# A change to a kernel

A Trainium2 kernel in Tile for eight cores. Each change is traced through the code before it is run; then its result is given, and at the end why.

## The inputs

From the reference program:

~~~python
D_MODEL = 1024
BATCH = 1
SEQ = 256
DEPTH = 1
HEAD_DIM = 128
H_DELTA = D_MODEL // HEAD_DIM
DK_DELTA = HEAD_DIM
DV_DELTA = HEAD_DIM
CONV_WIDTH = 4
CHUNK = 64
H_DIFF = D_MODEL // HEAD_DIM
DH_DIFF = HEAD_DIM // 2
DV_DIFF = HEAD_DIM
Q_BLOCK = 128
N_BUCKETS = 32
MAX_DISTANCE = 128
N_EXPERTS = 32
TOP_K = 4
D_FF = D_MODEL
SWIGLU_LIMIT = 7.0
SWIGLU_ALPHA = 1.702
EXPERT_BLOCK = 256
EPS = 1e-6
W_DELTA_QK = H_DELTA * DK_DELTA
W_DELTA_V = H_DELTA * DV_DELTA
W_DIFF_QK = H_DIFF * 2 * DH_DIFF
W_DIFF_V = H_DIFF * DV_DIFF
CONV_CH = 2 * W_DELTA_QK + W_DELTA_V
IN_SPLITS = (W_DELTA_QK, W_DELTA_QK, W_DELTA_V, W_DELTA_V, H_DELTA, H_DELTA,
             W_DIFF_QK, W_DIFF_QK, W_DIFF_V, D_MODEL, D_MODEL)
D_IN = sum(IN_SPLITS)
kernel_name = 'hybrid_gdn_diffattn_moe_block'
_drawn_inputs = setup_float32
def setup_float32(seed: int = 0) -> dict:
    key = jax.random.key(0)
    ks = jax.random.split(key, 24)
    def nrm(k, shape, scale):
        return scale * jax.random.normal(k, shape, jnp.float32)
    dt = jnp.exp(jax.random.uniform(ks[5], (DEPTH, H_DELTA), jnp.float32, math.log(1e-3), math.log(1e-1)))
    return {
        'x': nrm(ks[0], (BATCH, SEQ, D_MODEL), 1.0),
        'g_mix': 1.0 + nrm(ks[1], (DEPTH, D_MODEL), 0.02),
        'w_in': nrm(ks[2], (DEPTH, D_MODEL, D_IN), D_MODEL ** -0.5),
        'b_gate': nrm(ks[3], (DEPTH, 2, D_MODEL), 0.1),
        'conv_w': nrm(ks[4], (DEPTH, CONV_WIDTH, CONV_CH), CONV_WIDTH ** -0.5),
        'a_log': jnp.log(jax.random.uniform(ks[6], (DEPTH, H_DELTA), jnp.float32, 1.0, 16.0)),
        'dt_bias': dt + jnp.log(-jnp.expm1(-dt)),
        'g_delta_out': 1.0 + nrm(ks[7], (DEPTH, DV_DELTA), 0.02),
        'q_norm': 1.0 + nrm(ks[8], (DEPTH, DH_DIFF), 0.02),
        'k_norm': 1.0 + nrm(ks[9], (DEPTH, DH_DIFF), 0.02),
        'lambda_q1': nrm(ks[10], (DEPTH, DH_DIFF), 0.1),
        'lambda_k1': nrm(ks[11], (DEPTH, DH_DIFF), 0.1),
        'lambda_q2': nrm(ks[12], (DEPTH, DH_DIFF), 0.1),
        'lambda_k2': nrm(ks[13], (DEPTH, DH_DIFF), 0.1),
        'g_subln': 1.0 + nrm(ks[14], (DEPTH, DV_DIFF), 0.02),
        'rel_bias': nrm(ks[15], (N_BUCKETS, H_DIFF), 0.5),
        'w_o': nrm(ks[16], (DEPTH, D_MODEL, D_MODEL), D_MODEL ** -0.5),
        'g_ffn': 1.0 + nrm(ks[17], (DEPTH, D_MODEL), 0.02),
        'w_router': nrm(ks[18], (DEPTH, D_MODEL, N_EXPERTS), D_MODEL ** -0.5),
        'b_router': nrm(ks[19], (DEPTH, N_EXPERTS), 0.01),
        'w_up': nrm(ks[20], (DEPTH, N_EXPERTS, D_MODEL, 2 * D_FF), D_MODEL ** -0.5),
        'b_up': nrm(ks[21], (DEPTH, N_EXPERTS, 2 * D_FF), 0.02),
        'w_down': nrm(ks[22], (DEPTH, N_EXPERTS, D_FF, D_MODEL), D_FF ** -0.5),
        'b_down': nrm(ks[23], (DEPTH, N_EXPERTS, D_MODEL), 0.02),
    }
def setup_float32(seed=0):
    import zlib
    import numpy as np
    out = dict(_drawn_inputs(seed))
    spreads = {}
    factors = {'lambda_q1': 5.385, 'b_up': 5.65, 'b_down': 6.483, 'g_delta_out': 3.145}
    for name, (base, spread) in spreads.items():
        noise = np.random.default_rng([zlib.crc32(name.encode()), seed]).standard_normal(out[name].shape)
        drawn = base * np.exp(spread * noise) if base else spread * noise
        out[name] = __import__('jax').numpy.asarray(drawn.astype(out[name].dtype))
    for name, factor in factors.items():
        out[name] = (out[name] * factor).astype(out[name].dtype)
    return out
def setup_inputs():
    return {k: jnp.asarray(v).astype(jnp.bfloat16) for k, v in setup_float32(0).items()}
~~~

## The kernel

This version passes the check below. Parts that the changes do not touch are left out, as marked.

~~~python
from contextlib import ExitStack
import numpy as np
import ml_dtypes
import concourse.bass as bass
from concourse import mybir
BF = mybir.dt.bfloat16
HF = mybir.dt.float16
F32 = mybir.dt.float32
A = mybir.AluOpType
ACT = mybir.ActivationFunctionType
AX = mybir.AxisListType
ET = mybir.EngineType
EPS = 1e-6
ALL = [list(range(8))]
SEQ = ["m", "d", "m", "m", "b", "f", "d", "m", "b", "f", "d", "m", "f", "d", "m", "m", "r", "f", "f", "f",
 "mqfl", "mqfl", "mqvfgl", "mvqfgl", "mvqfgl", "mvqfg", "mvqfg", "mvqfgg", "mvqfgg", "mvqfgg", "mvqfgg", "mvqfg", "mfg", "mf", "f",
 "mf", "mf", "f", "m"]
CAP = 64
GATE = 23
NWARM = 11
def input_shard_spec():
    a = ("core_a", "core_b", "hbm")
    return {
        "w_up": (None, a, None, None),
        "w_down": (None, a, None, None),
        "b_up": (None, a, None),
        "b_down": (None, a, None),
        "w_o": (None, a, None),
        "a_log": (None, a),
        "dt_bias": (None, a),
        "rel_bias": (None, a),
    }
def _pack(cols):
    off, o = {}, 0
    for k, v in cols.items():
        off[k] = (o, o + v.shape[1])
        o += v.shape[1]
    return np.concatenate([np.asarray(v, np.float32) for v in cols.values()], 1).astype(np.float16), off
def _consts():
    i = np.arange(128)
    j, q = i[:, None], i[None, :]
    keep, mixc = {}, {}
    keep["ones"] = np.ones((128, 128))
    keep["su"] = (j < q).astype(np.float32)
    keep["sel16"] = (j % 16 == np.arange(16)[None, :]).astype(np.float32)
    for t in range(2):
        keep[f"selr{t}"] = (t * 16 + j % 16 == np.arange(32)[None, :]).astype(np.float32)
    keep["iota"] = np.broadcast_to(np.arange(1, CAP + 1)[None, :], (128, CAP))
    mixc["J"] = np.eye(128)[::-1]
    for n, s in enumerate([1, 2, 4, 8]):
        mixc[f"m{n}"] = -((j // (2 * s) == q // (2 * s)) & (j % (2 * s) < s) & (q % (2 * s) >= s)).astype(np.float32)
    mixc["tri"] = (j <= q).astype(np.float32)
    n = np.arange(256)
    nf = np.maximum(n, 1).astype(np.float32)
    large = 16 + (np.log(nf / np.float32(16)) / np.float32(np.log(8.0)) * np.float32(16)).astype(np.int32)
    bucket = np.where(n < 16, n, np.minimum(large, 31))
    oh = np.zeros((32, 384), np.float32)
    for m in range(256):
        oh[bucket[255 - m], m] = 1
    s4 = np.zeros((4, 4, CAP), np.float32)
    for k in range(4):
        s4[k, k, :] = 1
    bf = ml_dtypes.bfloat16
    return _pack(keep), _pack(mixc), oh.astype(bf), s4.reshape(4, 4 * CAP).astype(bf), np.eye(128).astype(np.float16)
def kernel(tc, ins, outs):
    nc = tc.nc
    V, S, T, G, SP = nc.vector, nc.scalar, nc.tensor, nc.gpsimd, nc.sync
    out = outs[0]
    (ck, koff), (cm, moff), coh, cs4, cid = _consts()
    h_k = nc.inline_tensor(ck, name="cst_k")
    h_m = nc.inline_tensor(cm, name="cst_m")
    h_oh = nc.inline_tensor(coh, name="cst_oh")
    h_s4 = nc.inline_tensor(cs4, name="cst_s4")
    h_id = nc.inline_tensor(cid, name="cst_id")
    def dep(a, b):
        tc.add_manual_dep(
            a.ins, b.ins.name,
            mybir.DependencyInfo(mybir.DependencyClass.Sync, mybir.DependencyReason.DATA), reason="order")
    with ExitStack() as st:
        cp = st.enter_context(tc.sbuf_pool(name="cp", bufs=1))
        wp = st.enter_context(tc.sbuf_pool(name="wp", bufs=28))
        cur = [cp]
        ps = st.enter_context(tc.psum_pool(name="ps", bufs=1))
        def sb(shape, dt, name, tag=None, bufs=None):
            return cur[0].tile(shape, dt, name=name, tag=tag or name, bufs=bufs)
        def x4(shape, dt, name):
            return cp.tile(shape, dt, name=name, tag="x4", bufs=2)
        def big(shape, dt, name):
            return wp.tile(shape, dt, name=name, tag="w")
        def bank(shape, dt, name, tag="b", bufs=8):
            return ps.tile(shape, dt, name=name, tag=tag, bufs=bufs)
        CK = sb([128, ck.shape[1]], HF, "CK")
        ident = sb([128, 128], HF, "ident")
        identb = sb([128, 128], BF, "identb")
        xo = sb([32, 1024], BF, "xo")
        bup = sb([128, 2048], BF, "bup")
        bdn = sb([4, 1024], BF, "bdn")
        s4 = sb([128, 4, CAP], BF, "s4")
        rowT = sb([128, 40], F32, "rowT")
        hgf = sb([128, 8, 128], F32, "hgf")
        hgb = hgf[:].rearrange("p a f -> p (a f)").bitcast(BF).rearrange("p (q t f) -> p q t f", q=4, t=2)
        hgw = sb([128, 2, 32], F32, "hgw")
        x2r = sb([128, 256], F32, "x2r")
        hrowf = sb([128, 128], F32, "hrowf")
        hrow = hrowf[:].bitcast(BF)
        wrow = sb([32, 32], F32, "wrow")
        wrg = sb([128, 8, 32], F32, "wrg")
        wr = sb([128, 8, 32], BF, "wr")
        epsT = sb([128, 1], F32, "epsT")
        gfk = sb([128, 8], BF, "gfk")
        ones = sb([128, 128], HF, "ones")
        br = sb([32, 32], BF, "br")
        mst = ExitStack()
        cur[0] = mst.enter_context(tc.sbuf_pool(name="mx", bufs=1))
        def ckc(n):
            a, b = koff[n]
            return CK[:, a:b]
        nm_ = cm.shape[1]
        CM = sb([128, nm_ + 5 * 128], HF, "CM")
        for n, o in (("tri1", 0), ("bd", 1), ("m4", 2), ("m5", 3), ("m6", 4)):
            moff[n] = (nm_ + o * 128, nm_ + o * 128 + 128)
        def cc(n):
            a, b = moff[n]
            return CM[:, a:b]
        def build_masks():
            G.memset(cc("tri1"), 1.0)
            G.memset(CM[:, nm_ + 128:], 0.0)
            for n, w, v in (("bd", 64, 1.0), ("m6", 64, -1.0), ("m5", 32, -1.0), ("m4", 16, -1.0)):
                for p in range(0, 128, 64 if n == "bd" else 2 * w):
                    c = moff[n][0] + p + (0 if n == "bd" else w)
                    G.memset(CM[p:p + w, c:c + w], v)
        triw = CM[:, moff["tri"][0]:moff["tri"][0] + 256]
        x_sb = x4([128, 2, 1024], BF, "x_sb")
        rows = sb([8, 128], BF, "rows")
        for t in range(2):
            SP.dma_start(out=x_sb[:, t, :], in_=ins["x"][0, t * 128:(t + 1) * 128, :])
        S.dma_start(out=ident[:], in_=h_id[:])
        S.dma_start(out=rows[0:8, :], in_=ins["g_mix"].rearrange("o (k c) -> (o k) c", k=8))
        pid = nc.partition_id()
        rowsB = sb([14, 128], BF, "rowsB")
        wib = [big([128, 2, 8, 128], BF, f"wi{i}") for i in range(5)]
        wi = [wib[i // 2][:, i % 2] for i in range(9)]
        offs = [1024, 0, 2048, 5136, 4112, 6160, 3072, 7184, 8208]
        w3 = ins["w_in"][0].rearrange("(k p) c -> p k c", p=128)
        wba = sb([128, 8, 16], BF, "wba")
        cw = ins["conv_w"][0]
        chain = []
        def load_wi(i):
            d = SP.dma_start(out=wi[i], in_=w3[:, :, bass.ds(pid * 128 + offs[i], 128)])
            if len(chain) >= 3:
                dep(d, chain[-3])
            chain.append(d)
        rowsC = sb([12, 128], BF, "rowsC")
        adt = sb([128, 2], BF, "adt")
        lmb = sb([1, 4, 64], BF, "lmb")
        rb = sb([32, 1], BF, "rb")
        oh = sb([32, 384], BF, "oh")
        wo = sb([128, 1024], BF, "wo")
        S.preload_act_table_set("natural_log_exp_and_others")
        load_wi(0)
        for g in (1, 0, 2):
            G.dma_start(out=rowsC[4 * g:4 + 4 * g, :], in_=cw[:, bass.ds(pid * 128 + g * 1024, 128)])
        SP.dma_start(out=wba[:], in_=w3[:, :, 4096:4112])
        G.dma_start(out=adt[:, 0:1], in_=ins["a_log"][:, :].partition_broadcast(128)[:, 0, :])
        G.dma_start(out=adt[:, 1:2], in_=ins["dt_bias"][:, :].partition_broadcast(128)[:, 0, :])
        SP.dma_start(out=CM[:, 0:nm_], in_=h_m[:])
        build_masks()
        G.dma_start(out=rb[:], in_=ins["rel_bias"][:, :])
        load_wi(3)
        G.dma_start(out=oh[:], in_=h_oh[:])
        for i, n in enumerate(["q_norm", "k_norm"]):
            for m in range(2):
                G.dma_start(out=rowsB[8 + i:9 + i, m * 64:(m + 1) * 64], in_=ins[n][:, :])
        V.memset(bup[:], 0.0)
        V.memset(s4[:], 0.0)
        load_wi(4)
        SP.dma_start(out=rowsB[10:12, :], in_=ins["b_gate"][0, :, bass.ds(pid * 128, 128)])
        SP.dma_start(out=rowsB[12:13, :], in_=ins["g_delta_out"][:, :])
        load_wi(1)
        SP.dma_start(out=rowsB[13:14, :], in_=ins["g_subln"][:, :])
        SP.dma_start(out=rowsB[0:8, :], in_=ins["g_ffn"].rearrange("o (k c) -> (o k) c", k=8))
        load_wi(2)
        load_wi(5)
        for i, n in enumerate(["lambda_q1", "lambda_q2", "lambda_k1", "lambda_k2"]):
            (G if i % 2 else SP).dma_start(out=lmb[:, i, :], in_=ins[n][:, :])
        load_wi(6)
        SP.dma_start(out=wr[:], in_=ins["w_router"][0].rearrange("(p k) e -> p k e", k=8))
        load_wi(7)
        for t in range(2):
            SP.dma_start(out=xo[t * 16:(t + 1) * 16, :], in_=ins["x"][0, bass.ds(pid * 16 + t * 128, 16), :])
        load_wi(8)
        SP.dma_start(out=gfk[:], in_=ins["g_ffn"].rearrange("o (p k) -> (o p) k", k=8))
        SP.dma_start(out=CK[:], in_=h_k[:])
        d = SP.dma_start(out=wo[:], in_=ins["w_o"][0])
        dep(d, chain[-3])
        chain.append(d)
        SP.dma_start(out=br[:], in_=ins["b_router"][:, :].partition_broadcast(32)[:, 0, :])
        SP.dma_start(out=bup[0:4, :], in_=ins["b_up"][0])
        SP.dma_start(out=bdn[:], in_=ins["b_down"][0])
        SP.dma_start(out=s4[0:4].rearrange("k a c -> k (a c)"), in_=h_s4[:])
        sh = {}
        wu = [[[None] * 2 for _ in range(4)] for _ in range(4)]
        wd = [[None] * 4 for _ in range(4)]
        def wpiece(shape, name, i):
            if i < 28 or i >= 36:
                return wp.tile(shape, BF, name=name, tag="w")
            return sh["wp2"].tile(shape, BF, name=name, tag="w2")
        def bulk(e, cuts=()):
            n = 12 * e
            src = ins["w_up"][0, e].rearrange("(h k p) c -> h p k c", p=128, k=4)
            for pr in range(2):
                for kh in range(2):
                    for b in range(2):
                        c = pr * 2 + b
                        if n in cuts:
                            yield
                        w = wpiece([128, 4, 512], f"wu{e}_{c}_{kh}", n)
                        n += 1
                        d = SP.dma_start(out=w[:], in_=src[kh][:, :, c * 512:(c + 1) * 512])
                        dep(d, chain[-3])
                        chain.append(d)
                        wu[e][c][kh] = w
            for c in range(4):
                if n in cuts:
                    yield
                w = wpiece([128, 2, 1024], f"wd{e}_{c}", n)
                n += 1
                d = SP.dma_start(out=w[:], in_=ins["w_down"][0, e, c * 256:(c + 1) * 256, :].rearrange("(k p) c -> p k c", p=128))
                dep(d, chain[-3])
                chain.append(d)
                wd[e][c] = w
        def bulk_all(e):
            for _ in bulk(e):
                pass
        bulk_all(0)
        b2 = bulk(1, cuts=(GATE,))
        next(b2)
        onesf = sb([128, 128], F32, "onesf")
        xpad = sb([128, 3, 260], HF, "xpad")
        dg = sb([128, 12, 128], HF, "dg")
        qkg = sb([128, 2], F32, "qkg")
        gs8 = sb([128, 1], F32, "gs8")
        hT = x4([128, 8, 256], HF, "hT")
        ss = sb([128, 2], F32, "ss")
        rs = sb([128, 2], F32, "rs")
        rsd = sb([128, 2, 128], F32, "rsd")
        rsb = sb([128, 256], F32, "rsb")
        jk = sb([128, 1024], BF, "jk", tag="f2", bufs=3)
        idf = sb([128, 128], F32, "idf")
        G1 = sb([128, 256], F32, "G1")
        G2 = sb([128, 256], F32, "G2")
        def f1(name, bufs=5):
            return sb([128, 256], F32, name, tag="f1", bufs=bufs)
        def sig_steps(o, z):
            S.activation(o, z, ACT.Exp, scale=-1.0)
            yield
            S.activation(o, o, ACT.Ln, bias=1.0)
            S.activation(o, o, ACT.Exp, scale=-1.0)
            yield
        def sig(o, z):
            for _ in sig_steps(o, z):
                pass
        def rsq(dst, src, scale):
            S.activation(dst, src, ACT.Ln, bias=epsT[:, 0:1], scale=scale)
            S.activation(dst, dst, ACT.Exp, scale=-0.5)
        def proj(dst, i):
            for k in range(8):
                T.matmul(dst, lhsT=wi[i][:, k, :], rhs=hT[:, k, :], start=(k == 0), stop=(k == 7))
                if k == 3:
                    yield
        def conv(g):
            pc = bank([128, 256], F32, f"pc{g}")
            for j in range(4):
                T.matmul(pc[:], lhsT=dg[:, g * 4 + j, :], rhs=xpad[:, g, j:j + 256], start=(j == 0), stop=(j == 3))
            return pc
        def ev(c, dst, src):
            if c == 0:
                V.tensor_copy(dst, src)
            else:
                S.copy(dst, src)
        def main():
            V.memset(epsT[:], EPS)
            V.memset(onesf[:], 1.0)
            V.memset(xpad[:, :, 0:3], 0.0)
            V.memset(ones[:], 1.0)
            V.tensor_copy(identb[:], ident[:])
            V.tensor_copy(idf[:], ident[:])
            pr = bank([128, 8], BF, "pr")
            T.transpose(out=pr[:], in_=rows[:], identity=identb[0:8, 0:8])
            V.tensor_copy(rowT[:, 0:8], pr[:])
            pT = [bank([128, 2, 256], BF, f"pT{kk}") for kk in range(4)]
            for t in range(2):
                for k in range(8):
                    T.transpose(out=pT[k // 2][:, k % 2, t * 128:(t + 1) * 128], in_=x_sb[:, t, k * 128:(k + 1) * 128], identity=identb[:])
            for t in range(2):
                S.activation(jk[:], x_sb[:, t, :], ACT.Square, accum_out=ss[:, t:t + 1])
            rsq(rs[:], ss[:], 1.0 / 1024)
            for k in range(2):
                V.tensor_scalar(hT[:, k, :], pT[k // 2][:, k % 2, :], rowT[:, k:k + 1], None, A.mult)
            for t in range(2):
                V.tensor_scalar(rsd[:, t, :], idf[:], rs[:, t:t + 1], None, A.mult)
            for k in (2, 3, 4):
                V.tensor_scalar(hT[:, k, :], pT[k // 2][:, k % 2, :], rowT[:, k:k + 1], None, A.mult)
            for k in (5, 6, 7):
                S.activation(hT[:, k, :], pT[k // 2][:, k % 2, :], ACT.Copy, scale=rowT[:, k:k + 1])
            pj = bank([128, 256], F32, "pjk")
            prC = bank([128, 12], BF, "prC")
            prs = bank([128, 256], F32, "prs")
            for k in range(8):
                T.matmul(pj[:], lhsT=wi[0][:, k, :], rhs=hT[:, k, :], start=(k == 0), stop=(k == 7))
                if k == 3:
                    T.transpose(out=prC[:], in_=rowsC[:], identity=identb[0:12, 0:12])
                    V.tensor_copy(rowT[:, 8:20], prC[:])
                    for j in (4, 5, 6, 7):
                        V.tensor_scalar(dg[:, j, :], ident[:], rowT[:, 8 + j:9 + j], None, A.mult)
                    for j in (0, 1, 2, 3, 8, 9, 10, 11):
                        G.tensor_scalar(dg[:, j, :], ident[:], rowT[:, 8 + j:9 + j], None, A.mult)
                if k == 5:
                    T.matmul(prs[:], lhsT=onesf[:], rhs=rsd[:].rearrange("p a b -> p (a b)"), start=True, stop=True)
            S.copy(rsb[:], prs[:])
            V.tensor_tensor(xpad[:, 1, 3:259], pj[:], rsb[:], A.mult)
            yield
            pc = conv(1)
            yield
            zk = f1("zk")
            V.tensor_scalar(zk[:], pc[:], -40.0, None, A.max)
            th = f1("thk")
            sig(th[:], zk[:])
            yield
# ... lines 330 to 346 left out
            E = sh["E"]
            AT = sb([128, 3, 128], HF, "AT")
# ... lines 349 to 365 left out
            for n in range(1, 7):
                IP = [None, None]
# ... lines 368 to 387 left out
            BT = sb([128, 128], HF, "BT")
# ... lines 389 to 422 left out
        def decay():
# ... lines 424 to 461 left out
            E = sb([128, 3, 128], F32, "E")
# ... lines 463 to 471 left out
        def qch():
# ... lines 473 to 501 left out
            QKT = sb([128, 3, 128], HF, "QKT")
# ... lines 503 to 530 left out
        def rowprep():
            prB = bank([128, 14], BF, "prB")
            T.transpose(out=prB[:], in_=rowsB[:], identity=identb[0:14, 0:14])
            V.tensor_copy(rowT[:, 20:34], prB[:])
            V.tensor_scalar(qkg[:, 0:1], rowT[:, 28:29], 0.125, None, A.mult)
            V.tensor_copy(qkg[:, 1:2], rowT[:, 29:30])
            V.tensor_scalar(gs8[:], rowT[:, 33:34], 0.8, None, A.mult)
            yield
        def bias():
            pf = bank([1, 384], F32, "pf")
            T.matmul(pf[:], lhsT=rb[:], rhs=oh[:], start=True, stop=True)
            yield
            fb = sb([1, 384], HF, "fb")
            V.tensor_copy(fb[:], pf[:])
            V.memset(fb[:, 256:384], -60000.0)
            Hk = sb([128, 256], HF, "Hk")
            src = fb[0:1, 0:256]
            src = bass.AP(src.tensor, src.offset, [list(src.ap[0]), [1, 128], [1, 256]])
            G.dma_start(out=Hk[:], in_=src)
            sh["Hk"] = Hk
# ... lines 551 to 612 left out
            at = sb([128, 384], HF, "at")
# ... lines 614 to 666 left out
        def warm():
            while True:
                pw = bank([128, 512], F32, "pw")
                T.matmul(pw[:], lhsT=ident[:], rhs=CM[:, 0:512], start=True, stop=True)
                yield
# ... lines 672 to 675 left out
            def run(seq):
                for c in seq:
                    if c == "m":
                        next(m, None)
                    elif c == "w":
                        next(wm)
                    else:
                        next(ch[c], "end")
# ... lines 684 to 690 left out
        cur[0] = st.enter_context(tc.sbuf_pool(name="moe", bufs=1, reuse_waits="tile"))
# ... lines 692 to 697 left out
            inc = c.remote_dma_broadcast_einops(recv[:], part[:], remote_sem=c.sems[0],
                                                rearrange="R (S p) t f -> S (R p) t f", sizes={"p": 16})
            c.wait_inc(c.sems[0], inc, acquire=[recv[:]])
        with tc.manual_schedule(engines={ET.PE, ET.DVE, ET.Activation}):
            pxt = bank([128, 8, 2, 16], F32, "pxt")
            pxr = bank([128, 256], F32, "pxr")
            for k in range(8):
                T.matmul(pxt[:, k], lhsT=xo[:, k::8], rhs=ident[0:32, 0:32], start=(k == 0), stop=False)
            for q in range(4):
                T.matmul(pxr[q * 32:q * 32 + 32, :], lhsT=ident[0:32, 0:32], rhs=xo[:, q * 256:(q + 1) * 256], start=True, stop=False)
            for k in range(8):
                for t in range(2):
                    T.matmul(pxt[:, k, t, :], lhsT=recv[:, t, k::8], rhs=ckc("sel16"), start=False, stop=(k == 7 and t == 1))
            x2T = sb([128, 8, 32], F32, "x2T")
            pxv = pxt[:].rearrange("p k t q -> p k (t q)")
            V.tensor_copy(x2T[:], pxv)
            sqx = sb([128, 8, 32], BF, "sqx")
            S.activation(sqx[:], pxv, ACT.Square)
            for t in range(2):
                for q in range(4):
                    T.matmul(pxr[q * 32:q * 32 + 32, :], lhsT=ckc(f"selr{t}"), rhs=recv[:, t, q * 256:(q + 1) * 256], start=False, stop=(t == 1))
            pss = bank([128, 2], F32, "pss")
            plg = bank([32, 64], F32, "plg")
            def logits(ks):
                for k in ks:
                    T.matmul(plg[:, 0:32], lhsT=x2T[:, k, :], rhs=wrg[:, k, :], start=(k == 0), stop=(k == 7))
            for k in range(8):
                for q in range(4):
                    T.matmul(pss[q * 32:q * 32 + 32, 0:1], lhsT=sqx[:, k, :], rhs=ones[:, 0:1], start=(k == 0), stop=(k == 7))
            logits(range(8))
            for i in range(NWARM):
                pw = bank([128, 512], F32, f"warm{i}") if i == 0 else pw
                T.matmul(pw[:], lhsT=identb[:], rhs=bup[:, 0:512], start=True, stop=True)
            rr = sb([128, 1], F32, "rr")
            S.activation(rr[:], pss[:, 0:1], ACT.Ln, bias=epsT[:, 0:1], scale=1.0 / 1024)
            S.activation(rr[:], rr[:], ACT.Exp, scale=-0.5)
            S.activation(hrow[:, 0:256], pxr[:], ACT.Copy, scale=rr[:, 0:1])
            lg = sb([32, 32], F32, "lg")
            V.scalar_tensor_tensor(lg[:], plg[:, 0:32], rr[0:32, 0:1], br[:], A.mult, A.add)
            mx8 = sb([32, 8], F32, "mx8")
            V.max(mx8[:], lg[:])
            nm = sb([32, 1], F32, "nm")
            V.tensor_scalar(nm[:], mx8[:, 0:1], -1.0, None, A.mult)
            V.memset(mx8[:, 4:8], 3e38)
            lr = sb([32, 32], F32, "lr")
            V.match_replace(lr[:], mx8[:], lg[:], -3e38)
            ex = sb([32, 32], F32, "ex")
            S.activation(ex[:], lg[:], ACT.Exp, bias=nm[:, 0:1])
            tdum = sb([1, 1], F32, "tdum")
            S.activation(tdum[:], nm[0:1, 0:1], ACT.Tanh)
            esum = sb([32, 1], F32, "esum")
            V.scalar_tensor_tensor(ex[:], lr[:], -2.9e38, ex[:], A.is_lt, A.mult, accum_out=esum[:])
            V.reciprocal(esum[:], esum[:])
            wlast = V.tensor_scalar(wrow[:], ex[:], esum[:, 0:1], None, A.mult)
            V.tensor_copy(x2r[:], pxr[:])
        n0 = len(chain)
        for _ in b2:
            pass
        dep(chain[n0], wlast)
        bulk_all(2)
        if True:
            inc = c.remote_dma_broadcast_einops(hgf[:], hrowf[:], remote_sem=c.sems[1],
                                                repeat="R (a p) f -> S (R p) a f", sizes={"p": 16})
            incw = c.remote_dma_broadcast_einops(hgw[:], wrow[:], remote_sem=c.sems[2],
                                                 repeat="R (t p) f -> S (R p) t f", sizes={"p": 16})
            c.wait_inc(c.sems[1], inc, acquire=[hgf[:]])
            c.wait_inc(c.sems[2], incw, acquire=[hgw[:]])
        blk.close()
        wl = sb([128, 2, 4], F32, "wl")
        mk = sb([128, 2, 4], BF, "mk")
        ppos = bank([128, 3, 4], F32, "ppos")
        posm = sb([128, 2, 4], F32, "posm")
        Pm = sb([128, 2, 4, CAP], BF, "Pm")
        Pw = sb([128, 2, 4, 2, CAP], BF, "Pw")
        xsT = sb([128, 8, 4, CAP], BF, "xsT")
        cnt = sb([1, 5], mybir.dt.int32, "cnt")
        part2 = x4([128, 2, 2, 512], BF, "part2")
        PwT = sb([128, 4, 256], BF, "PwT")
        def combine_weights():
            for t in range(2):
                for e in range(4):
                    V.tensor_scalar(Pw[:, t, e], ckc("iota").unsqueeze(1).to_broadcast([128, 2, CAP]), posm[:, t, e:e + 1],
                                    wl[:, t, e:e + 1], A.is_equal, A.mult)
            pPw = bank([128, 4, 256], BF, "pPw")
            for e in range(4):
                for t in range(2):
                    T.transpose(out=pPw[:, e, t * 128:(t + 1) * 128], in_=Pw[:, t, e, :, :].rearrange("p a b -> p (a b)"), identity=identb[:])
            S.copy(PwT[:], pPw[:])
            wlb = sb([128, 2, 4], BF, "wlb")
            V.tensor_copy(wlb[:], wl[:])
            pwl = bank([4, 256], BF, "pwl")
            for t in range(2):
                T.transpose(out=pwl[:, t * 128:(t + 1) * 128], in_=wlb[:, t, :], identity=identb[:])
            wlT = sb([4, 256], BF, "wlT")
            V.tensor_copy(wlT[:], pwl[:])
            return wlT
        def bias_down(wlT):
            for t in range(2):
                for b in range(2):
                    acc[t][b] = bank([128, 512], F32, f"acc{t}{b}")
                    T.matmul(acc[t][b][:], lhsT=wlT[:, t * 128:(t + 1) * 128], rhs=bdn[:, b * 512:(b + 1) * 512], start=True, stop=False)
        def overflow(e, j, wuo, wdo, bks):
            n = f"{e}{j}"
            po = sb([128, 2], F32, "po" + n, tag="o_po")
            V.tensor_scalar(po[:], posm[:, :, e], -float(CAP * j), None, A.add)
            pm = sb([128, 2, 2, CAP], BF, "pm" + n, tag="o_pm")
            for t in range(2):
                V.tensor_scalar(pm[:, 0, t], ckc("iota"), po[:, t:t + 1], None, A.is_equal)
                V.tensor_scalar(pm[:, 1, t], ckc("iota"), po[:, t:t + 1], wl[:, t, e:e + 1], A.is_equal, A.mult)
            px = bks[0][:].rearrange("p (k c) -> p k c", k=8)
            for k in range(8):
                for t in range(2):
                    T.matmul(px[:, k], lhsT=hgb[:, k // 2, t, (k % 2) * 128:(k % 2) * 128 + 128], rhs=pm[:, 0, t], start=(t == 0), stop=(t == 1))
            xs = sb([128, 8, CAP], BF, "oxs" + n, tag="o_xs")
            V.tensor_tensor(xs[:], px, rowT[:, 20:28].unsqueeze(2).to_broadcast([128, 8, CAP]), A.mult)
            pw = bks[2][0:CAP, 0:256].rearrange("p (t c) -> p t c", t=2)
            for t in range(2):
                T.matmul(pw[:, t, :], lhsT=pm[:, 1, t], rhs=identb[:], start=True, stop=True)
            pwT = sb([CAP, 2, 128], BF, "opwT" + n, tag="o_pwT")
            S.copy(pwT[:], pw)
            acT = sb([128, 8, CAP], BF, "oac" + n, tag="o_acT")
            for c in range(4):
                pu = bks[1][0:CAP, :]
                T.matmul(pu, lhsT=s4[:, e, :], rhs=bup[:, c * 512:(c + 1) * 512], start=True, stop=False)
                for k in range(8):
                    T.matmul(pu, lhsT=xs[:, k, :], rhs=wuo[c * 2 + k // 4][:, k % 4, :], start=False, stop=(k == 7))
                gm = sb([CAP, 256], F32, f"ogm{n}{c}", tag="gm", bufs=2)
                lc = sb([CAP, 256], F32, f"olc{n}{c}", tag="lc", bufs=2)
                tg = sb([CAP, 256], F32, f"otg{n}{c}", tag="tg", bufs=2)
                ac = sb([CAP, 256], BF, f"oac{n}{c}", tag="ac", bufs=2)
                V.tensor_scalar(gm[:], pu[:, 0::2], 7.0, None, A.min)
                S.activation(tg[:], gm[:], ACT.Tanh, scale=0.851)
                V.tensor_scalar(lc[:], pu[:, 1::2], -7.0, 7.0, A.max, A.min)
                V.scalar_tensor_tensor(lc[:], lc[:], 1.0, gm[:], A.add, A.mult)
                V.scalar_tensor_tensor(ac[:], tg[:], 1.0, lc[:], A.add, A.mult)
                pa = bks[2][:, 0:2 * CAP].rearrange("p (i c) -> p i c", i=2)
                for i in range(2):
                    T.matmul(pa[:, i, :], lhsT=ac[:, i * 128:(i + 1) * 128], rhs=identb[0:CAP, 0:CAP], start=True, stop=True)
                S.copy(acT[:, c * 2:c * 2 + 2, :], pa)
            ye = sb([CAP, 1024], BF, "oye" + n, tag="o_ye")
            for b in range(2):
                sl = slice(b * 512, (b + 1) * 512)
                py = bks[b][0:CAP, :]
                for k in range(8):
                    T.matmul(py, lhsT=acT[:, k, :], rhs=wdo[k // 2][:, k % 2, sl], start=(k == 0), stop=(k == 7))
                S.activation(ye[:, sl], py, ACT.Copy, scale=0.5)
                for t in range(2):
                    T.matmul(bks[2][:], lhsT=pwT[:, t, :], rhs=ye[:, sl], start=True, stop=True)
                    of = sb([128, 512], F32, f"of{n}{b}{t}", tag="o_f")
                    S.copy(of[:], bks[2][:])
                    V.tensor_tensor(acc[t][b][:], acc[t][b][:], of[:], A.add)
        def all_overflow():
            engs = (ET.PE, ET.DVE, ET.Activation, ET.SP)
            cntv = nc.values_load(cnt[0:1, 4:5], engines=engs, min_val=0, max_val=256)
            with tc.If(cntv > CAP, preferred_fallthrough_block=False):
                bks = [bank([128, 512], F32, f"obk{i}") for i in range(3)]
                wuo = [wp.tile([128, 4, 512], BF, name=f"wuo{i}", tag="w") for i in range(8)]
                wdo = [wp.tile([128, 2, 1024], BF, name=f"wdo{i}", tag="w") for i in range(4)]
                for e in range(4):
                    ce = nc.values_load(cnt[0:1, e:e + 1], engines=engs, min_val=0, max_val=256)
                    with tc.If(ce > CAP, preferred_fallthrough_block=False):
                        src = ins["w_up"][0, e].rearrange("(h k p) c -> h p k c", p=128, k=4)
                        for c in range(4):
                            for kh in range(2):
                                SP.dma_start(out=wuo[c * 2 + kh][:], in_=src[kh][:, :, c * 512:(c + 1) * 512])
                        for c in range(4):
                            SP.dma_start(out=wdo[c][:], in_=ins["w_down"][0, e, c * 256:(c + 1) * 256, :].rearrange("(k p) c -> p k c", p=128))
                        for j in range(1, 256 // CAP):
                            with tc.If(ce > CAP * j, preferred_fallthrough_block=False):
                                overflow(e, j, wuo, wdo, bks)
        acc = [[None] * 2 for _ in range(2)]
        actT, acs, yes = {}, {}, {}
        pus, pys = {}, {}
        def up_mm(e, pr, ks):
            if ks[0] == 0:
                if pr == 0:
                    actT[e] = sb([128, 4, 128], BF, f"actT{e}", tag="actT", bufs=2)
                pus[e, pr] = bank([128, 512], F32, f"pu{e}{pr}")
                for b in range(2):
                    cb = pr * 2 + b
                    T.matmul(pus[e, pr][b * 64:b * 64 + 64, :], lhsT=s4[:, e, :], rhs=bup[:, cb * 512:(cb + 1) * 512], start=True, stop=False)
            pu = pus[e, pr]
            for k in ks:
                for b in range(2):
                    T.matmul(pu[b * 64:b * 64 + 64, :], lhsT=xsT[:, k, e, :], rhs=wu[e][pr * 2 + b][k // 4][:, k % 4, :],
                             start=False, stop=(k == 7))
        def up_el(e, pr):
            pu = pus[e, pr]
            gm = sb([128, 256], F32, f"gm{e}{pr}", tag="gm", bufs=2)
            lc = sb([128, 256], F32, f"lc{e}{pr}", tag="lc", bufs=2)
            tg = sb([128, 256], F32, f"tg{e}{pr}", tag="tg", bufs=2)
            ac = sb([128, 256], BF, f"ac{e}{pr}", tag="ac", bufs=2)
            V.tensor_scalar(gm[:], pu[:, 0::2], 7.0, None, A.min)
            S.activation(tg[:], gm[:], ACT.Tanh, scale=0.851)
            V.tensor_scalar(lc[:], pu[:, 1::2], -7.0, 7.0, A.max, A.min)
            V.scalar_tensor_tensor(lc[:], lc[:], 1.0, gm[:], A.add, A.mult)
            V.scalar_tensor_tensor(ac[:], tg[:], 1.0, lc[:], A.add, A.mult)
            acs[e, pr] = ac
        def tr(e, pr):
            pat = bank([128, 2, 128], F32, f"paT{e}{pr}")
            for j in range(2):
                for h in range(2):
                    c = j * 128 + h * 64
                    T.matmul(pat[h * 64:h * 64 + 64, j, :], lhsT=acs[e, pr][:, c:c + 64], rhs=identb[:], start=True, stop=True)
            S.copy(actT[e][:, pr * 2:pr * 2 + 2, :], pat[:])
        def down(e, kts):
            if kts[0] == 0:
                pys[e] = bank([128, 512], F32, f"py{e}")
            py = pys[e]
            for kt in kts:
                pr, hh, j = kt // 4, (kt // 2) % 2, kt % 2
                for b in range(2):
                    T.matmul(py[b * 64:b * 64 + 64, :], lhsT=actT[e][:, pr * 2 + j, hh * 64:hh * 64 + 64],
                             rhs=wd[e][kt // 2][:, kt % 2, b * 512:(b + 1) * 512], start=(kt == 0), stop=(kt == 7))
            if kts[-1] == 7:
                ye = sb([128, 512], BF, f"ye{e}", tag="ye", bufs=2)
                S.activation(ye[:], py[:], ACT.Copy, scale=0.5)
                yes[e] = ye
        acc = [[None] * 2 for _ in range(2)]
        def comb(e):
            for t in range(2):
                for b in range(2):
                    T.matmul(acc[t][b][:], lhsT=PwT[b * 64:b * 64 + 64, e, t * 128:(t + 1) * 128], rhs=yes[e][b * 64:b * 64 + 64, :],
                             start=False, stop=(e == 3))
        with tc.manual_schedule(engines={ET.PE, ET.DVE, ET.Activation}):
            lo, hi = range(0, 4), range(4, 8)
            wsl = hgw[:, :, bass.ds(pid * 4, 4)]
            V.tensor_scalar(mk[:], wsl, 0.0, None, A.is_gt)
            T.matmul(ppos[:, 0, :], lhsT=ckc("su"), rhs=mk[:, 0, :], start=True, stop=True)
            T.matmul(ppos[:, 1, :], lhsT=ckc("ones"), rhs=mk[:, 0, :], start=True, stop=False)
            T.matmul(ppos[:, 1, :], lhsT=ckc("su"), rhs=mk[:, 1, :], start=False, stop=True)
            for t in range(2):
                T.matmul(ppos[:, 2, :], lhsT=ckc("ones"), rhs=mk[:, t, :], start=(t == 0), stop=(t == 1))
            V.scalar_tensor_tensor(posm[:], ppos[:, 0:2, :], 1.0, mk[:], A.add, A.mult)
            for t in range(2):
                V.tensor_tensor(Pm[:, t], ckc("iota").unsqueeze(1).to_broadcast([128, 4, CAP]),
                                posm[:, t, :].unsqueeze(2).to_broadcast([128, 4, CAP]), A.is_equal)
            V.tensor_copy(wl[:], wsl)
            V.tensor_copy(cnt[:, 0:4], ppos[0:1, 2, :])
            V.tensor_reduce(cnt[:, 4:5], ppos[0:1, 2, :], AX.X, A.max)
            for k in range(8):
                pgx = bank([128, 4 * CAP], F32, f"pgx{k}")
                for t in range(2):
                    T.matmul(pgx[:], lhsT=hgb[:, k // 2, t, (k % 2) * 128:(k % 2) * 128 + 128], rhs=Pm[:, t], start=(t == 0), stop=(t == 1))
                gk = rowT[:, 20 + k:21 + k]
                if k % 2 == 0:
                    V.tensor_scalar(xsT[:, k], pgx[:], gk, None, A.mult)
                else:
                    S.activation(xsT[:, k], pgx[:], ACT.Copy, scale=gk)
            for e in range(4):
                up_mm(e, 0, lo)
                if e == 0:
                    wlT = combine_weights()
                    bulk_all(3)
                else:
                    tr(e - 1, 1)
                up_mm(e, 0, hi)
                up_el(e, 0)
                if e == 0:
                    bias_down(wlT)
                if e:
                    down(e - 1, hi)
                up_mm(e, 1, lo)
                tr(e, 0)
                if e:
                    comb(e - 1)
                up_mm(e, 1, hi)
                up_el(e, 1)
                down(e, lo)
            tr(3, 1)
            down(3, hi)
            comb(3)
            all_overflow()
        V.tensor_copy(part2[:, 0, 0, :], acc[0][0][:])
        S.copy(part2[:, 0, 1, :], acc[1][0][:])
        V.tensor_copy(part2[:, 1, 0, :], acc[0][1][:])
        S.copy(part2[:, 1, 1, :], acc[1][1][:])
        recv2 = x4([128, 2, 2, 512], BF, "recv2")
        with tc.collective(replica_groups=ALL, shared_outs=[recv2[:]], sems=2) as c:
            for b in range(2):
                inc = c.remote_dma_broadcast_einops(recv2[:, b], part2[:, b], remote_sem=c.sems[b],
                                                    rearrange="R (S p) t f -> S (R p) t f", sizes={"p": 16})
            for b in range(2):
                c.wait_inc(c.sems[b], inc, acquire=[recv2[:, b]])
        orow = sb([128, 256], BF, "orow")
        pr2 = [bank([128, 256], F32, f"pr2{b}") for b in range(2)]
        for b in range(2):
            hs = slice(b * 64, b * 64 + 64)
            for t in range(2):
                for q in range(2 * b, 2 * b + 2):
                    T.matmul(pr2[b][q * 32:q * 32 + 32, :], lhsT=ckc(f"selr{t}"), rhs=recv2[:, b, t, (q % 2) * 256:(q % 2) * 256 + 256],
                             start=(t == 0), stop=(t == 1))
            V.tensor_tensor(orow[hs, :], pr2[b][hs, :], x2r[hs, :], A.add)
        og = x4([128, 2, 4, 256], BF, "og")
        with tc.collective(replica_groups=ALL, shared_outs=[og[:]], sems=2) as c:
            for b in range(2):
                inc = c.remote_dma_broadcast_einops(og[:, b], orow[b * 64:b * 64 + 64, :], remote_sem=c.sems[b],
                                                    repeat="R (a p) f -> S (R p) a f", sizes={"p": 16})
            for b in range(2):
                c.wait_inc(c.sems[b], inc, acquire=[og[:, b]])
        for b in range(2):
            for t in range(2):
                (SP if t == 0 else S).dma_start(out=out[0, t * 128:(t + 1) * 128, b * 512:(b + 1) * 512].rearrange("p (q f) -> p q f", q=2),
                                                in_=og[:, b].rearrange("p (q t) f -> p q t f", q=2)[:, :, t, :])
~~~

## The check

Each version is built for the chip and then run in the instruction-level simulator with its race detector on. The run must end, and the outputs must be finite and agree with the reference within bounds. A version can fail by a data race, a semaphore race, a deadlock, NaN or inf, wrong values, a read of memory that it has not written, or a refusal by the build. The simulator fills memory that was never written with NaN and refuses most reads of bytes that still belong to an earlier tile. Tile gives a tile its slot at its first write; tiles of one tag take their slots in the order in which the code first writes them, while other ready work may be reordered; a deadlock over slots is found when the kernel is built.

## Change 1, to the kernel above

~~~diff
--- before.py
+++ after.py
@@ -136,6 +136,7 @@
             SP.dma_start(out=x_sb[:, t, :], in_=ins["x"][0, t * 128:(t + 1) * 128, :])
         S.dma_start(out=ident[:], in_=h_id[:])
         S.dma_start(out=rows[0:8, :], in_=ins["g_mix"].rearrange("o (k c) -> (o k) c", k=8))
+        SP.dma_start(out=CK[:], in_=h_k[:])
         pid = nc.partition_id()
         rowsB = sb([14, 128], BF, "rowsB")
         wib = [big([128, 2, 8, 128], BF, f"wi{i}") for i in range(5)]
@@ -183,6 +184,10 @@
         load_wi(5)
         for i, n in enumerate(["lambda_q1", "lambda_q2", "lambda_k1", "lambda_k2"]):
             (G if i % 2 else SP).dma_start(out=lmb[:, i, :], in_=ins[n][:, :])
+        SP.dma_start(out=br[:], in_=ins["b_router"][:, :].partition_broadcast(32)[:, 0, :])
+        SP.dma_start(out=bup[0:4, :], in_=ins["b_up"][0])
+        SP.dma_start(out=bdn[:], in_=ins["b_down"][0])
+        SP.dma_start(out=s4[0:4].rearrange("k a c -> k (a c)"), in_=h_s4[:])
         load_wi(6)
         SP.dma_start(out=wr[:], in_=ins["w_router"][0].rearrange("(p k) e -> p k e", k=8))
         load_wi(7)
@@ -190,14 +195,9 @@
             SP.dma_start(out=xo[t * 16:(t + 1) * 16, :], in_=ins["x"][0, bass.ds(pid * 16 + t * 128, 16), :])
         load_wi(8)
         SP.dma_start(out=gfk[:], in_=ins["g_ffn"].rearrange("o (p k) -> (o p) k", k=8))
-        SP.dma_start(out=CK[:], in_=h_k[:])
         d = SP.dma_start(out=wo[:], in_=ins["w_o"][0])
         dep(d, chain[-3])
         chain.append(d)
-        SP.dma_start(out=br[:], in_=ins["b_router"][:, :].partition_broadcast(32)[:, 0, :])
-        SP.dma_start(out=bup[0:4, :], in_=ins["b_up"][0])
-        SP.dma_start(out=bdn[:], in_=ins["b_down"][0])
-        SP.dma_start(out=s4[0:4].rearrange("k a c -> k (a c)"), in_=h_s4[:])
         sh = {}
         wu = [[[None] * 2 for _ in range(4)] for _ in range(4)]
         wd = [[None] * 4 for _ in range(4)]
@@ -824,7 +824,7 @@
                 gm = sb([CAP, 256], F32, f"ogm{n}{c}", tag="gm", bufs=2)
                 lc = sb([CAP, 256], F32, f"olc{n}{c}", tag="lc", bufs=2)
                 tg = sb([CAP, 256], F32, f"otg{n}{c}", tag="tg", bufs=2)
-                ac = sb([CAP, 256], BF, f"oac{n}{c}", tag="ac", bufs=2)
+                ac = sb([CAP, 256], BF, f"oac{n}{c}", tag="o_ac")
                 V.tensor_scalar(gm[:], pu[:, 0::2], 7.0, None, A.min)
                 S.activation(tg[:], gm[:], ACT.Tanh, scale=0.851)
                 V.tensor_scalar(lc[:], pu[:, 1::2], -7.0, 7.0, A.max, A.min)
@@ -945,6 +945,8 @@
                 else:
                     S.activation(xsT[:, k], pgx[:], ACT.Copy, scale=gk)
             for e in range(4):
+                if e == 3:
+                    all_overflow()
                 up_mm(e, 0, lo)
                 if e == 0:
                     wlT = combine_weights()
@@ -967,7 +969,6 @@
             tr(3, 1)
             down(3, hi)
             comb(3)
-            all_overflow()
         V.tensor_copy(part2[:, 0, 0, :], acc[0][0][:])
         S.copy(part2[:, 0, 1, :], acc[1][0][:])
         V.tensor_copy(part2[:, 1, 0, :], acc[0][1][:])
~~~

### Trace

1. The hunks in order.
   - `CK` load: moved ahead of `pid` on SP.
   - Loads of `br`, `bup[0:4]`, `bdn`, `s4[0:4]`: moved from after `wo` to before `load_wi(6)`.
   - Overflow `ac`: tag `ac` (two slots) becomes `o_ac`, pool default of one slot, [64, 256] BF.
   - `all_overflow()`: moved from after `comb(3)` to the head of trip e = 3. It touches PSUM tag `b`, tags `w`, `gm`, `lc`, `tg`, `o_*`, and `acc`.

2. `CK`: `CK = sb([128, ck.shape[1]], HF, "CK")` and `h_k` is fp16, so this remains a same-dtype load on SP. Its printed readers (`ckc("sel16")`, `ckc("iota")`) come much later, and the load is not in `chain`, so `chain[-3]` names the same transfers as before.

3. Does a memset now land after its load? `V.memset(bup[:], 0.0)` and `V.memset(s4[:], 0.0)` stand before `load_wi(4)`; the moved loads stand after `load_wi(5)`. Zeros come first, rows 0 to 3 second, and Tile tracks the write-after-write. `br` and `bdn` have no other printed writer. The values are unchanged.

4. State at the new call, after trip e = 2: `down(1, hi)`, `comb(1)`, `up_el(2, 1)` and `down(2, lo)` have been written. Still to come are `tr(2, 1)`, `down(2, hi)` and `comb(2)`. Live things are the four `acc`, `pys[2]` with kt 0 to 3 summed, `acs[2,1]`, `actT[2]`, expert 2's `wd`, and all of expert 3's weights.

5. Are three more banks available out of eight? `pus[2,1]` has its last reads in `up_el(2, 1)`, `pat` of `tr(2, 0)` in its `S.copy`; `ppos` and `pgx` ended earlier. Live: 4 + 1 = 5. `bks` makes exactly 8. Inside `overflow` no further bank is taken. Afterwards trip 3 holds `acc` 4, `pys[2]`, `pus[3,0]` and `pat`: 7. The bank count fits with nothing to spare.

6. Tag `w`, 28 slots. First writes run: 5 `wib`, pieces 0..23, 24..27, then 36..47; pieces 28..35 use `w2`. At the call the 12 pieces of expert 3 are unread. Pieces 12..23 ended with `down(1, hi)`, and 24..27 (`wu[2]`, c = 0 and 1) ended in `up_mm(2, 0, ...)`. So 16 slots can be free against the 12 of `wuo` and `wdo`. Could expert 3's loads need a release from after the branch? They need slots of experts 0 and 1, whose readers all precede it. No cycle appears.

7. Scratch tags. Main `ac` tiles alternate over two slots and `acs[2,1]` is unread; `o_ac` leaves it alone. With one slot, trip c = 0 writes `ac`, PE reads it into `pa`, and c = 1 waits for those reads, which precede it on PE; c = 3 is the same. `gm`, `lc` and `tg` of `up_el(2, 1)` have all been read. `actT[2]` is not shared, since overflow uses `o_acT`. The growth is 512 bytes per partition; the pool total cannot be formed from the printed lines.

8. Does `V.tensor_tensor(acc[t][b][:], acc[t][b][:], of[:], A.add)` survive the later `comb(2)` and `comb(3)`? `bias_down` opened each bank with `start=True` over 128 by 512, setting every written-bit. The Trainium skill's PSUM page says VectorE writes leave those bits alone and that a later matmul without the first flag adds where the bit is set. `comb(2)` with `start=False` therefore adds to the enlarged value. Only one tensor input is in PSUM, the output is fp32, and addition order differs merely by rounding.

9. Does any `start=True` in overflow clear a live group's bits? The same page limits the clearing to the output's own bank. `bks` banks differ from `pys[2]` and `acc`, so kt 4 to 7 still add onto kt 0 to 3. PE and DVE on one `acc` bank are serialized by Tile's bank tracking.

10. Inputs of the moved block: `cnt`, `posm`, `wl`, `hgb`, `rowT`, `s4` and `bup` are written before trip 0's `up_mm` or earlier, and none is rewritten. `acc` is rebound by the second `acc = ...` before any use, and is filled in trip 0. `values_load` reads `cnt[0:1, 4:5]`, written by the reduce. All SP work ahead of the branch can finish without anything behind it.

11. Weighing: no fault was found. The riskiest new access is the DVE update of `acc` halfway through its matmul group; as to the written-bits it is closed by `start=True` in `bias_down` together with `start=False` in `comb`. A branch between `down(2, lo)` and `down(2, hi)` and the exact bank fit are further risks. Parts of `main` and other generators are left out, but the moved operands do not lead there. The forecast is a pass.

Verdict before the run: it passes the check (chance of passing: 80 in 100).

### Result

The version passed the check.

## Why change 1 passed

A near version deadlocked:

~~~text
concourse.bass_interp.DeadlockException: Deadlock detected!
Tile oac010_1495 (needed by I-1410, BassTileConditionalBlock from kernel.py::852) is waiting for a slot of tag 'ac' of pool 'moe' (bufs=2); only 1 of that tag's slots is held (by ac21_1382), but this control-flow block can't start until as many are free as its body uses.
If the tiles on a line above must be live at the same time, raise bufs= for their tag or give some of them another tag.
Core 0, ins I-3332, InstMatmult from kernel.py::878 deadlocked waiting for instruction I-1410, BassTileConditionalBlock from kernel.py::852 to start in instruction I-3332
[cut]
~~~

From that version to this one:

~~~diff
--- before.py
+++ after.py
@@ -825,5 +825,5 @@
                 lc = sb([CAP, 256], F32, f"olc{n}{c}", tag="lc", bufs=2)
                 tg = sb([CAP, 256], F32, f"otg{n}{c}", tag="tg", bufs=2)
-                ac = sb([CAP, 256], BF, f"oac{n}{c}", tag="ac", bufs=2)
+                ac = sb([CAP, 256], BF, f"oac{n}{c}", tag="o_ac")
                 V.tensor_scalar(gm[:], pu[:, 0::2], 7.0, None, A.min)
                 S.activation(tg[:], gm[:], ACT.Tanh, scale=0.851)
~~~

Moving `all_overflow()` to the head of trip e = 3 puts it between `up_el(2, 1)`, which writes `acs[2,1]`, and `tr(2, 1)`, its only reader. That `ac` tile is therefore live across the outer `tc.If`. The near version's overflow tile used `tag="ac", bufs=2`.

The message gives the rule for tag `ac`: this control-flow block cannot start until as many slots of that tag are free as its body uses. It reports the block waiting for a slot of tag `ac` with one of two held by `ac21_1382`. That tile is freed only by matmuls written after the block, and matmul I-3332 waits for the block to start. Counting from the diff's line numbers, line 852 is the outer `tc.If` and line 878 is the `start=True` matmul of `up_mm`, so I-3332 is most plausibly the first matmul of `up_mm(3, 0, lo)`, which is written between the block and `tr(2, 1)`.

`tag="o_ac"` breaks the cycle: only overflow tiles use that one slot, so nothing outside holds it. The other shared tags also fit. `gm`, `lc` and `tg` have had their last reads in `up_el(2, 1)`. PSUM tag `b` has 4 `acc` plus `pys[2]` live, and 3 `bks` make 8. Tag `w` has 28 slots less expert 3's 12, leaving 16 for 12.

In the kernel before the change, the call after `comb(3)` protected the shared `ac` tag: every main `ac` tile had been read by then.

On a chip. No chip run of this version is shown, and a pass in the simulator leaves that open.

The trace in hindsight. Step 7 decided it: "acs[2,1] is unread; o_ac leaves it alone". It did not state the block-start rule, and step 11 ranked the `acc` update as the main risk instead.

Step 7, "which precede it on PE", is loosely put: the reads do precede trip c = 1's matmuls on PE, but the waiting write of `ac` is `V.scalar_tensor_tensor`, on DVE. Step 6, "They need slots of experts 0 and 1", fits the printed tiles: 5 + 24 + 4 + 12 = 45 over 28 slots, so 17 are reused, the 5 `wib` and 12 of experts 0 and 1. The other 12 slots of experts 0 and 1 and the four of pieces 24..27 are the 16 left for `wuo` and `wdo`.

The pass settles the slot and bank doubts. No printed line shows that a count exceeded `CAP`, so the `acc` addition of steps 8 and 9 may be not run.

To carry over. When a conditional block is moved into a software-pipelined loop, list for each tag its body uses the tiles written before the block and read after it, and check that the slots left free cover what the body uses beyond those tiles.
